# A change to a kernel

A Trainium2 kernel in raw Bass. Each change is traced through the code before it is run; then its result is given, and at the end why.

## The inputs

From the reference program:

~~~python
D_MODEL = 2048
BATCH = 1
SEQ = 256
DEPTH = 1
N_BRANCH = 4
BRANCH_WIDTH = 512
GLA_HEADS = 4
GLA_DK = 64
GLA_DV = 128
GLA_LOWRANK = 16
GLA_NORMALIZER = 16.0
GLA_CHUNK = 64
LRU_WIDTH = 512
LRU_BLOCKS = 4
LRU_BLOCK_DIM = LRU_WIDTH // LRU_BLOCKS
LRU_CONV = 4
LRU_C = 8.0
NSA_HEADS = 4
NSA_DH = 128
NSA_CMP_LEN = 32
NSA_CMP_STRIDE = 16
NSA_SEL_BLOCK = 64
NSA_SEL_TOPK = 16
NSA_WINDOW = 512
NSA_QBLOCK = 128
RWKV_HEADS = 8
RWKV_DH = 64
RWKV_WIDTH = RWKV_HEADS * RWKV_DH
RWKV_W_LORA = 96
RWKV_A_LORA = 96
RWKV_G_LORA = 256
RWKV_SPLITS = (RWKV_WIDTH, RWKV_WIDTH, RWKV_WIDTH, RWKV_W_LORA, RWKV_A_LORA, RWKV_G_LORA)
RWKV_IN = sum(RWKV_SPLITS)
NUM_BUCKETS = 32
MAX_DISTANCE = 128
D_FF = 5632
FFN_CONV = 3
IN_SPLITS = (
    GLA_HEADS * GLA_DK, GLA_HEADS * GLA_DK, GLA_HEADS * GLA_DV, GLA_HEADS * GLA_DV, GLA_LOWRANK,
    LRU_WIDTH, LRU_WIDTH,
    NSA_HEADS * NSA_DH, 6 * NSA_DH, 3 * NSA_HEADS,
    RWKV_IN,
    N_BRANCH * D_MODEL,
)
NEG_BIG = 1e9
def setup_inputs(seed=0):
    out = dict(first_inputs(seed))
    for name, value in second_inputs(seed + 1).items():
        if name != "x":
            out[name + "_2"] = value
    return out
def setup_inputs(seed=0):
    import zlib
    import numpy as np
    out = dict(_drawn_inputs(seed))
    spreads = {}
    factors = {'gla_out_norm': 4.087,
     'lru_b_a': 8.0,
     'lru_b_i': 8.0,
     'nsa_cmp_pos': 3.434,
     'nsa_q_norm': 8.0,
     'nsa_k_norm': 8.0,
     'rwkv_k_k': 8.0,
     'rwkv_k_a': 3.949,
     'rwkv_ln_w': 4.517,
     'rwkv_ln_b': 8.0,
     'ffn_conv_b': 4.5,
     'norm_g_2': 4.515,
     'diff_lam_2': 4.853,
     'diff_subln_g_2': 31.97,
     'final_norm_g_2': 8.094}
    for name, (base, spread) in spreads.items():
        noise = np.random.default_rng([zlib.crc32(name.encode()), seed]).standard_normal(out[name].shape)
        drawn = base * np.exp(spread * noise) if base else spread * noise
        out[name] = __import__('jax').numpy.asarray(drawn.astype(out[name].dtype))
    for name, factor in factors.items():
        out[name] = (out[name] * factor).astype(out[name].dtype)
    return out
~~~

## The kernel

This version passes the check below. Parts that the changes do not touch are left out, as marked.

~~~python
import math
from contextlib import ExitStack
import numpy as np
import concourse.bass as bass
from concourse import mybir
F32 = mybir.dt.float32
F32R = mybir.dt.float32r
ALU = mybir.AluOpType
ACT = mybir.ActivationFunctionType
AX = mybir.AxisListType
P = 128
S = 256
D = 2048
KT = D // P
FF = 5632
FB = FF // P
DOWN_K = 11
DOWN_SLABS = FB // DOWN_K
RING = 4
# ... lines 20 to 29 left out
N_GATES = 64
# ... lines 31 to 34 left out
G_GATES = G_IN_B + N_MIX - 12
G_BRANCH = G_GATES + N_GATES
G_OUT = G_BRANCH + KT
G_UP = G_OUT + KT
G_DOWN = G_UP + 2 * FB
G_IN2 = [G_DOWN + KT * DOWN_SLABS, G_DOWN + KT * DOWN_SLABS + KT + 4]
G_OUT2 = [G_IN2[0] + KT, G_IN2[1] + KT]
G_END = G_OUT2[1] + 4
# ... lines 43 to 48 stand in the diff
    return DOWN_UNITS if G_DOWN <= g < G_IN2[0] else (4, 4, 4, 4)
def units(g):
    n = 4 * (min(g, G_DOWN) - G_SPLIT)
    if g > G_DOWN:
        n += 3 * (min(g, G_IN2[0]) - G_DOWN)
# ... lines 54 to 57 left out
COLS = {}
# ... lines 59 to 73 left out
C_ID, C_ONES, C_BLK, C_STRICT, C_INCL, C_LEVEL, C_RESET = 0, 128, 256, 384, 512, 640, 1408
N_CONST1 = 1664
C2_R64, C2_R32, C2_COS64, C2_SIN64, C2_COS32, C2_SIN32 = 0, 128, 256, 512, 768, 1024
C2_CAUSAL, C2_DIL, C2_STRICT, C2_BEFORE = 1280, 1536, 1792, 2048
N_CONST2 = 2304
def build(nc, xT, cols, small, const1, const2, bucket, flip, w_mix, w_cmp, w_gate, w_branch, w_out, w_up, w_down,
          w_in2, w_out2, bias_scratch, out):
    ctx = ExitStack()
    with ctx:
        def sb(name, shape):
            return ctx.enter_context(nc.sbuf_tensor(name, shape, F32))
        signals = {}
        def sig(name):
            if name not in signals:
                signals[name] = ctx.enter_context(nc.semaphore(name))
            return signals[name]
        ring = sb("ring", [P, RING, KT, P])
        x_sb = sb("x_sb", [P, KT, S])
# ... lines 92 to 101 left out
        Q = nc.alloc_sbuf_tensor_at("Q", [P, 15872], F32, offset=z_base + 4 * 8192)
# ... lines 103 to 106 left out
        m_hi, m_lo = halves("merged", 24576, 28672, KT)
        h_hi, h_lo = halves("normed", 0, 4096, KT)
        a_hi, a_lo = halves("ffn_act", 8192, 8192 + FB * S, FB)
        w_hi, w_lo = halves("weights", 32768, 34816, UNITS, 512)
        py_hi, py_lo = halves("attn_out", 24064, 25088, 4)
        stream = ctx.enter_context(nc.psum_tensor("stream", [P, 2, 512], F32))
        M = ctx.enter_context(nc.psum_tensor("M", [P, 6, 512], F32))
        ident = c1[:, C_ID:C_ID + P]
        ones = c1[:, C_ONES:C_ONES + P]
        blk64 = c1[:, C_BLK:C_BLK + P]
# ... lines 117 to 134 left out
        def bank(a, n=1):
            return M[:, a:a + n, :].rearrange("p a b -> p (a b)")
# ... lines 137 to 182 left out
        def c2(a, n):
            return W[:, 1536 + a:1536 + a + n]
        def q_at(a, n):
            return Q[:, a:a + n]
        def p_blocks(b, n=1):
            return q_at(S * b, S * n)
        p_probs = [q_at(4096, 1024), q_at(5120, 2048)]
        p_probT, p_vtok = q_at(7168, 1536), q_at(8704, 512)
        p_o, p_sq, p_tmp = q_at(11264, 1024), q_at(12288, 512), q_at(12800, 3072)
        p_stat = q_at(10240, 96)
        def prob(t):
            return two_tiles(q_at(4096, 1536), t)
        def prob_maps(maps, t):
            return p_probs[t].rearrange("p (m s) -> p m s", m=8) if maps == 8 else prob(t)
        def logit_banks(rows, t):
            if rows == 4:
                return [M[:, 0, :], M[:, 1, :], stream[:, 0, :], stream[:, 1, :]] if t == 0 else \
                    [M[:, 2 + i, :] for i in range(4)]
            return [M[:, 1, :], M[:, 3, :]] if t == 0 else [M[:, 4, :], M[:, 5, :]]
        def am(hd):
            return 2 * (hd % 2) + hd // 2
# ... lines 204 to 206 left out
        def stick_z(t):
            return two_tiles(q_at(4096, 1536), t)
# ... lines 209 to 212 left out
        def diff_tmp(t):
            return two_tiles(p_tmp[:, 0:1536], t)
# ... lines 215 to 221 left out
        up_bank = [stream[:, 0, 0:S], stream[:, 1, 0:S], M[:, 2, 0:S], M[:, 3, 0:S]]
        r_y2, r_ssum = g_at(11264, 1024), w_at(0, 256).rearrange("p (j i) -> p j i", j=4)
        written = {}
        def nth(name):
            written[name] = written.get(name, 0) + 1
            return written[name]
        def fill(g, it=0):
# ... lines 229 to 231 left out
        def unit(g, j, it=0, step=RING):
            return units(g) + j + (units(g + step) - units(g)) * it
        def slab_done(g, it=0, step=RING):
            return UNITS + unit(g, len(unit_tiles(g)), it, step)
# ... lines 236 to 326 left out
        def _(pe):
            mm = nc.tensor.matmul
            def block_sum(dst, src, w):
                n = src.shape[1]
                for a in range(0, n, 512):
                    last = mm(dst[:, a:min(a + 512, n)], w, src[:, a:min(a + 512, n)], start=True, stop=True)
                return last
# ... lines 334 to 639 left out
            def rwkv_norm():
                pe.wait_ge(sig("rw_ycopy"), 4)
                block_sum(bank(0, 2), r_y, blk64).then_inc(sig("rw_mean"), 1)
                gate_halves(3)
# ... lines 644 to 707 stand in the diff
            project(G_IN_A + 4, 4, 2)
# ... lines 709 to 747 left out
                    gate_halves(CHUNK_HALVES[c])
# ... lines 749 to 758 stand in the diff
                    for i in range(n):
                        if ready is not None:
# ... lines 761 to 809 stand in the diff
                    if part == 0:
# ... lines 811 to 839 stand in the diff
            f = nc.scalar.activation
            def norm_root(k):
                act.wait_ge(sig("norm_sum"), k + 1)
                f(rs[:, :], M[:, 0, 0:S], ACT.Sqrt, bias=eps_col, scale=1.0 / D).then_inc(sig("root_ready"), 1)
            def copy_blocks(g0, e0, n, dst, e_dst, name="block_out", ahead=0):
                def one(u, it):
                    act.wait_ge(sig("slab_done"), g0 + u + 1 + RING * it)
                    nc.scalar.copy(dst[:, bass.ds(S * (e_dst + u) + S * RING * it, S)]
                                   if not isinstance(it, int) else dst[:, S * (e_dst + u):S * (e_dst + u + 1)],
                                   stream[:, (e0 + u) % 2, 0:S]).then_inc(sig(name), 1)
# ... lines 850 to 858 left out
            def gate_halves(n):
                for _ in range(n):
                    e, part = halves_run[0] // 2, halves_run[0] % 2
# ... lines 862 to 890 left out
            def nsa_exp(t):
# ... lines 892 to 896 left out
                for a in range(2):
                    for hd in range(4):
                        m = 4 + 4 * a + hd
                        pm = pr[:, a, hd, 0:P * (t + 1)]
# ... lines 901 to 911 left out
            def lru():
# ... lines 913 to 919 left out
                for j in range(4):
                    last = f(l_a[:, S * j:S * (j + 1)], bank(0, 2)[:, S * j:S * (j + 1)], ACT.Sigmoid,
                             bias=col("b_a", j))
# ... lines 923 to 1010 left out
            def rwkv_norm():
                act.wait_ge(sig("rw_centred"), 1)
                f(r_tmp, r_y, ACT.Square).then_inc(sig("rw_ysq"), 1)
                gate_halves(3)
# ... lines 1015 to 1055 stand in the diff
            f(W[:, 0:4096], x_sb[:, :, :].rearrange("p k t -> p (k t)"), ACT.Square).then_inc(sig("x_squares"), 1)
            norm_root(0)
# ... lines 1058 to 1096 left out
            def hi(g, it=0, step=RING, then=None):
                act.wait_ge(slot_in(g), fill(g) + 4 * step * it)
                k = 0
                for j, n in enumerate(unit_tiles(g)):
                    act.wait_ge(sig("unit_done"), unit(g, j, it, step) + 1)
                    u = (units(g) + j) % UNITS
                    nc.scalar.copy(w_hi[:, u, 0:P * n], ring[:, g % RING, k:k + n, :].rearrange("p k f -> p (k f)")) \
                        .then_inc(sig("hi_ready"), 1)
                    if then:
                        then(j)
                    k += n
            def norm_hi(k):
                for n in range(KT):
                    act.wait_ge(sig("norm_tmp"), KT * (k - 1) + n + 1)
# ... lines 1111 to 1116 stand in the diff
                hi(G_SPLIT + u + 1, it)
                act.wait_ge(sig("unit_done"), slab_done(G_SPLIT + u, it))
                a = S * (MIX_GATES + u)
                f(G[:, bass.ds(a + S * 4 * it, S)], stream[:, (e0 + u) % 2, 0:S], ACT.Sigmoid) \
                    .then_inc(sig("block_out"), 1)
            late_gate(0, 0)
            act.wait_ge(sig("moving_split"), 4)
            for q in range(4):
                nc.scalar.copy(y2_hi[:, 4 * q:4 * q + 4, :], y_sb[:, 4 * q:4 * q + 4, :]).then_inc(sig("moving_hi"), 1)
# ... lines 1126 to 1149 left out
            def tap(i, p):
                act.wait_ge(sig("unit_done"), slab_done(G_UP + 1) + 8 * i)
                act.wait_ge(sig("ffn_act"), i + 1)
                for v in range(2):
                    f(ffn_buf[:, p, v, :], up_bank[2 * p + v], ACT.Identity,
                      bias=cv[:, bass.ds(i + COLS["fconv_b"][0] + FB * v, 1)],
                      scale=cv[:, bass.ds(i + COLS["fconv_w"][0] + 2 * 2 * FB + FB * v, 1)]) \
# ... lines 1157 to 1160 left out
            def up(i, p, it=0, peel=None):
                first = i if peel is not None else 2 + p
# ... lines 1163 to 1177 left out
            with act.Fori(0, KT // 2 - 1) as it:
                for u in range(8):
                    hi(G_DOWN + u + 1, it, 8)
            for u in range(8 * (KT // 2 - 1), 8 * (KT // 2)):
                hi(G_DOWN + u + 1)
# ... lines 1183 to 1202 stand in the diff
        @block.vector
        def _(dve):
            v = nc.vector
            def norm_apply(k, gain, dst):
                dve.wait_ge(sig("root_ready"), ROOT["norm", k])
# ... lines 1208 to 1224 left out
            def lo(g, it=0, step=RING, then=None):
                k = 0
                for j, n in enumerate(unit_tiles(g)):
                    dve.wait_ge(sig("hi_ready"), unit(g, j, it, step) + 1)
                    u = (units(g) + j) % UNITS
                    v.tensor_tensor(w_lo[:, u, 0:P * n], ring[:, g % RING, k:k + n, :].rearrange("p k f -> p (k f)"),
                                    w_hi[:, u, 0:P * n].bitcast(F32), ALU.subtract).then_inc(sig("lo_ready"), 1)
                    if then:
                        then(j)
                    k += n
# ... lines 1235 to 1265 left out
            def nsa_softmax(t):
                pr = n_prob.rearrange("p (a h s) -> p a h s", a=2, h=4)
                scale = P ** -0.5
# ... lines 1269 to 1504 left out
            def rwkv_chunk(c):
                cb = 64 * (c % 2)
                rows = slice(cb, cb + 64)
# ... lines 1508 to 1528 left out
            def rwkv_norm():
# ... lines 1530 to 1547 left out
                v.tensor_tensor(r_y, r_y, r_bonus, ALU.add).then_inc(sig("dve_step"), 1)
                dve.wait_ge(sig("dve_step"), nth("dve_step"))
# ... lines 1550 to 1561 stand in the diff
                        dve.wait_ge(sig("const2_in"), 16)
                    v.tensor_tensor(tmp.rearrange("p (b t) -> p b t", b=4),
                                    bank(0, 2).rearrange("p (b t) -> p b t", b=4), over(c2(sn, S), 4), ALU.mult)
                    v.tensor_tensor(qv, qv, over(c2(cs, S), 4), ALU.mult).then_inc(sig("dve_step"), 1)
# ... lines 1566 to 1580 stand in the diff
                                                          ALU.mult, ALU.add)
                        last.then_inc(sig("dve_step"), 1)
                        dve.wait_ge(sig("dve_step"), nth("dve_step"))
                        v.tensor_reduce(p_stat[:, maps * t:maps * (t + 1)], pm, AX.X, ALU.max, negate=True) \
                            .then_inc(sig("at_max"), 1)
                        dve.wait_ge(sig("at_max"), nth("at_max"))
                    else:
# ... lines 1588 to 1599 stand in the diff
                        dve.wait_ge(sig("dve_step"), nth("dve_step"))
                        v.tensor_scalar(l, l, -LAMBDA_INIT, None, ALU.add).then_inc(sig("dve_step"), 1)
                        dve.wait_ge(sig("dve_step"), nth("dve_step"))
                        odd = inv.rearrange("p (m i j) -> p m i j", i=2, j=2)[:, :, 1, :]
                        v.tensor_scalar(odd, odd, l, None, ALU.mult).then_inc(sig("dve_step"), 1)
                        dve.wait_ge(sig("dve_step"), nth("dve_step"))
# ... lines 1606 to 1625 stand in the diff
                        w = P * (t + 1)
                        z, sp_ = stick_z(t), stick_s(t)
                        v.scalar_tensor_tensor(sp_, z, 0.0, sp_, ALU.max, ALU.add).then_inc(sig("dve_step"), 1)
# ... lines 1629 to 1638 left out
                        dve.wait_ge(sig("dve_step"), nth("dve_step"))
# ... lines 1640 to 1649 stand in the diff
                    v.tensor_scalar(p_sq, p_sq, col("subln"), 1.0 - LAMBDA_INIT, ALU.mult, ALU.mult) \
                        .then_inc(sig("dve_step"), 1)
                    dve.wait_ge(sig("dve_step"), nth("dve_step"))
                    v.tensor_tensor(p_sq, p_sq, gate, ALU.mult).then_inc(sig("dve_step"), 1)
                    dve.wait_ge(sig("dve_step"), nth("dve_step"))
                    v.tensor_tensor(y, M[:, 3, :], p_sq, ALU.mult).then_inc(sig("at_y"), 1)
                    dve.wait_ge(sig("at_y"), nth("at_y"))
                else:
                    dve.wait_ge(sig("at_o"), t0 + 1)
                    v.tensor_tensor(y, M[:, 3, :], gate, ALU.mult).then_inc(sig("at_y"), 1)
                    dve.wait_ge(sig("at_y"), nth("at_y"))
                yv = y.rearrange("p (k t) -> p k t", k=2)
                v.tensor_copy(py_hi[:, 2 * half:2 * half + 2, :], yv).then_inc(sig("dve_step"), 1)
# ... lines 1663 to 1668 stand in the diff
            v.memset(tiny[:, 21:22], 64e-5)
            v.memset(tiny[:, 22:23], 1.0).then_inc(sig("tiny_set"), 1)
            v.memset(tiny[:, 80:81], 0.0).then_inc(sig("merge_read"), 2)
            v.memset(tiny[:, 81:82], 0.0).then_inc(sig("res_add"), 2)
# ... lines 1673 to 1675 left out
            v.memset(tiny[:, 85:86], 0.0).then_inc(sig("unit_done"), UNITS)
# ... lines 1677 to 1769 left out
            def up(i, p, it=0, peel=None):
                first = i if peel is not None else 2 + p
# ... lines 1772 to 1800 left out
            for i in range(2):
# ... lines 1802 to 1804 left out
                v.tensor_reduce(tiny[:, 24 + i:25 + i], lt, AX.X, ALU.add) \
                    .then_inc(sig("lam_dot" if i else "dve_step"), 1)
                dve.wait_ge(sig("lam_dot" if i else "dve_step"), nth("lam_dot" if i else "dve_step"))
# ... lines 1808 to 1826 stand in the diff
                else:
                    norm_apply(4, "final", o_sb)
def _constants():
    i = np.arange(P)
# ... lines 1831 to 1842 left out
    c2 = np.zeros((P, N_CONST2), np.float32)
    tok = np.arange(S)
    for width, at_r, at_c, at_s in ((64, C2_R64, C2_COS64, C2_SIN64), (32, C2_R32, C2_COS32, C2_SIN32)):
        half = width // 2
        for p in range(P):
            first = p % width < half
# ... lines 1849 to 1868 left out
def _slabs(w, kt):
    n = w.shape[1] // P
    return np.ascontiguousarray(w.reshape(kt, P, n, P).transpose(2, 1, 0, 3))
def kernel(**inputs):
# ... lines 1873 to 1887 left out
    for b, lo, hi in ((B_KV, 3088, 3856), (B_Q, 2576, 3088), (B_LX, 1552, 2576), (B_GQ, 0, 1536),
                      (B_R, 3868, 5404), (B_XW, 5404, 5500), (B_XA, 5500, 5596), (B_XG, 5596, 5852)):
# ... lines 1890 to 1892 left out
    parts = {
# ... lines 1894 to 1901 left out
        "subln": np.tile(a["diff_subln_g_2"].reshape(-1), 2)[:, None], "pos": a["nsa_cmp_pos"][0].T,
# ... lines 1903 to 1919 left out
    c1, c2, bucket = _constants()
    up = _slabs(a["ffn_up"][0], KT)
# ... lines 1922 to 1928 stand in the diff
        "flip": np.ascontiguousarray(np.eye(P, dtype=np.float32)[::-1]),
        "w_mix": _slabs(wm, KT),
        "w_cmp": np.concatenate([a[n][0].reshape(2, KT, P, P).transpose(0, 2, 1, 3)
# ... lines 1932 to 1938 stand in the diff
    for name, x in arrays.items():
        x = np.ascontiguousarray(x)
        arrays[name] = x
        args[name] = nc.dram_tensor(name, x.shape, _mybir.dt.from_np(x.dtype), kind="ExternalInput").ap()
# ... lines 1943 to 1947 left out
~~~

## The check

Each version is built for the chip and then run in the instruction-level simulator with its race detector on. The run must end, and the outputs must be finite and agree with the reference within bounds. A version can fail by a data race, a semaphore race, a deadlock, NaN or inf, wrong values, a read of memory that it has not written, or a refusal by the build. The simulator fills memory that was never written with NaN and refuses most reads of bytes that still belong to an earlier tile.

## Change 1, to the kernel above

~~~diff
--- before.py
+++ after.py
@@ -43,6 +43,8 @@
 MIX_GATES = 36
 G_SPLIT = G_GATES + MIX_GATES
 UNITS = 4
+ATTENTIONS = (0, 1, 3, 2)
+MORE = ((2, 1, 2, 1, 2), (0, 0, 2, 0, 0), (2, 1, 4, 1, 0), (0, 0, 2, 0, 0))
 CHUNK_HALVES = (2, 3, 2, 2)
 DOWN_UNITS = (4, 4, 3)
 def unit_tiles(g):
@@ -644,64 +646,6 @@
                 pe.wait_ge(sig("rw_ysq"), 1)
                 block_sum(bank(2, 2), r_tmp, blk64).then_inc(sig("rw_var"), 1)
                 gate_halves(4)
-            def attention(layer, half):
-                t0 = 2 * layer + half
-                q, k, v = p_blocks(8 * half, 2), p_blocks(8 * half + 2, 2), p_blocks(8 * half + 4, 2)
-                pe.wait_ge(sig("block2_out"), 16 * layer + 8 * half + 6)
-                if t0:
-                    pe.wait_ge(sig("at_y"), t0)
-                if t0 != 3:
-                    rot = c2(C2_R64 if layer == 0 else C2_R32, P)
-                    if t0 == 0:
-                        pe.wait_ge(sig("const2_in"), 16)
-                    for a in range(2):
-                        last = mm(M[:, a, :], rot, p_blocks(8 * half + 2 * a, 2), start=True, stop=True)
-                    last.then_inc(sig("at_rot"), 1)
-                for j in range(2):
-                    for st in range(2):
-                        last = nc.tensor.transpose(M[:, 2, S * st + P * j:S * st + P * (j + 1)],
-                                                   v[:, S * j + P * st:S * j + P * (st + 1)], ident)
-                last.then_inc(sig("at_vT"), 1)
-                pe.wait_ge(sig("at_vtok"), t0 + 1)
-                pe.wait_ge(sig("at_qk"), min(t0 + 1, 3))
-                rows = 4 if t0 == 2 else 2
-                kd = P // rows
-                if t0 == 2:
-                    pe.wait_ge(sig("block2_out"), 2 * KT)
-                for t in range(2):
-                    w = P * (t + 1)
-                    for i in range(rows):
-                        lo = kd * i
-                        for j in range(2):
-                            last = mm(logit_banks(rows, t)[i][:, w * j:w * (j + 1)],
-                                      q[lo:lo + kd, S * j + P * t:S * j + P * (t + 1)],
-                                      k[lo:lo + kd, S * j:S * j + w], start=True, stop=True)
-                    last.then_inc(sig("at_logits"), 1)
-                if t0 == 3:
-                    pe.wait_ge(sig("stick_exp"), 1)
-                else:
-                    pe.wait_ge(sig("at_prob"), t0 + 1)
-                for t in range(2):
-                    for hd in range(4):
-                        for st in range(t + 1):
-                            n = 4 * t + hd * (t + 1) + st
-                            src = diff_tmp(t) if t0 == 2 else prob(t)
-                            last = nc.tensor.transpose(bank(0, 3)[:, P * n:P * (n + 1)],
-                                                       src[:, am(hd), P * st:P * (st + 1)], ident)
-                last.then_inc(sig("at_turned"), 1)
-                pe.wait_ge(sig("at_PT"), t0 + 1)
-                for t in range(2):
-                    for hd in range(4):
-                        lo, j = 64 * (hd % 2), hd // 2
-                        o = M[lo:lo + 64, 3, S * j + P * t:S * j + P * (t + 1)]
-                        for st in range(t + 1):
-                            n = 4 * t + hd * (t + 1) + st
-                            last = mm(o, p_vtok[:, S * st + 64 * hd:S * st + 64 * hd + 64],
-                                      p_probT[:, P * n:P * (n + 1)], start=st == 0, stop=st == t)
-                last.then_inc(sig("at_o"), 1)
-                if t0 == 2:
-                    pe.wait_ge(sig("at_osq"), 1)
-                    block_sum(M[:, 4, :], p_sq, blk64).then_inc(sig("at_oss"), 1)
             pe.wait_ge(sig("const1_in"), 16)
             norm_sum(0)
             project(G_IN_A, 0, 1, ("h_ready", 0))
@@ -749,10 +693,12 @@
             rwkv_norm()
             assert halves_run[0] == 2 * MIX_GATES
             def split_slab(g, out_ap, hi, lo, it=0, step=RING, start=True, stop=True, ready=None,
-                           moving=None):
+                           moving=None, free=None):
                 k, tiles = 0, unit_tiles(g)
                 for j, n in enumerate(tiles):
                     pe.wait_ge(sig("lo_ready"), unit(g, j, it, step) + 1)
+                    if free is not None:
+                        free(j)
                     if moving is not None:
                         pe.wait_ge(sig(moving[0]), moving[1] + moving[2] * j)
                     u = units(g) + j
@@ -761,49 +707,140 @@
                             pe.wait_ge(sig("h_ready"), ready + k + 1)
                         whi, wlo = w_hi[:, u % UNITS, P * i:P * (i + 1)], w_lo[:, u % UNITS, P * i:P * (i + 1)]
                         first, end = start(j, i), stop(j, i)
-                        mm(out_ap(j), whi, hi(k), start=first, stop=False)
-                        mm(out_ap(j), whi, lo(k), start=False, stop=False)
-                        last = mm(out_ap(j), wlo, hi(k), start=False, stop=end)
+                        mm(out_ap(j, i), whi, hi(k), start=first, stop=False)
+                        mm(out_ap(j, i), whi, lo(k), start=False, stop=False)
+                        last = mm(out_ap(j, i), wlo, hi(k), start=False, stop=end)
                         k += 1
                     last.then_inc(sig("unit_done"), 1)
             def whole(g):
                 n = len(unit_tiles(g))
                 return {"start": lambda j, i: j == 0 and i == 0,
                         "stop": lambda j, i: j == n - 1 and i == unit_tiles(g)[-1] - 1}
+            def nh(k):
+                return h_hi[:, k, :]
+            def nl(k):
+                return h_lo[:, k, :]
+            steps = [0]
+            def more(n):
+                for _ in range(n):
+                    layer, e = divmod(steps[0], KT + 4)
+                    if e < KT:
+                        if layer or e >= 2:
+                            pe.wait_ge(sig("block2_out"), 16 * layer + e - 1)
+                        split_slab(G_IN2[layer] + e, lambda j, i: stream[:, e % 2, 0:S], nh, nl,
+                                   ready=KT * (2 + layer) if e == 0 else None, **whole(G_UP))
+                    else:
+                        half, part = divmod(e - KT, 2)
+                        def free(j):
+                            n = 4 * part + j
+                            if n >= 2 and half == 0:
+                                pe.wait_ge(sig("out_half"), 8 * layer + n - 1)
+                            if n < 2 and half == 1:
+                                pe.wait_ge(sig("out_half"), 8 * layer + 7 + n)
+                            if n >= 2 and half == 1:
+                                pe.wait_ge(sig("res_add"), 2 + KT * (2 + layer) + 2 * (n - 1))
+                        split_slab(G_OUT2[layer] + e - KT, lambda j, i: stream[:, j % 2, S * (i // 2):S * (i // 2 + 1)],
+                                   lambda k: py_hi[:, 2 * half + k % 2, :], lambda k: py_lo[:, 2 * half + k % 2, :],
+                                   start=lambda j, i: i % 2 == 0, stop=lambda j, i: i % 2 == 1, free=free,
+                                   moving=("moving_split", 8 + 2 * layer + half + 1, 0))
+                    steps[0] += 1
+            def attention(layer, half):
+                t0 = 2 * layer + half
+                kind = ATTENTIONS[t0]
+                more(MORE[t0][0])
+                q, k, v = p_blocks(8 * half, 2), p_blocks(8 * half + 2, 2), p_blocks(8 * half + 4, 2)
+                pe.wait_ge(sig("block2_out"), 16 * layer + 8 * half + 6)
+                if t0:
+                    pe.wait_ge(sig("at_y"), t0)
+                if kind != 3:
+                    rot = c2(C2_R64 if layer == 0 else C2_R32, P)
+                    if t0 == 0:
+                        pe.wait_ge(sig("const2_in"), 16)
+                    for a in range(2):
+                        last = mm(M[:, a, :], rot, p_blocks(8 * half + 2 * a, 2), start=True, stop=True)
+                    last.then_inc(sig("at_rot"), 1)
+                more(MORE[t0][1])
+                for j in range(2):
+                    for st in range(2):
+                        last = nc.tensor.transpose(M[:, 2, S * st + P * j:S * st + P * (j + 1)],
+                                                   v[:, S * j + P * st:S * j + P * (st + 1)], ident)
+                last.then_inc(sig("at_vT"), 1)
+                pe.wait_ge(sig("at_vtok"), t0 + 1)
+                if kind != 3:
+                    pe.wait_ge(sig("at_qk"), kind + 1)
+                rows = 4 if kind == 2 else 2
+                kd = P // rows
+                if kind == 2:
+                    pe.wait_ge(sig("block2_out"), 2 * KT)
+                for t in range(2):
+                    w = P * (t + 1)
+                    for i in range(rows):
+                        lo = kd * i
+                        for j in range(2):
+                            last = mm(logit_banks(rows, t)[i][:, w * j:w * (j + 1)],
+                                      q[lo:lo + kd, S * j + P * t:S * j + P * (t + 1)],
+                                      k[lo:lo + kd, S * j:S * j + w], start=True, stop=True)
+                    last.then_inc(sig("at_logits"), 1)
+                if kind == 2:
+                    pe.wait_ge(sig("at_max"), 6)
+                more(MORE[t0][2])
+                if kind == 3:
+                    pe.wait_ge(sig("stick_exp"), 1)
+                else:
+                    pe.wait_ge(sig("at_prob"), kind + 1)
+                for t in range(2):
+                    for hd in range(4):
+                        for st in range(t + 1):
+                            n = 4 * t + hd * (t + 1) + st
+                            src = diff_tmp(t) if kind == 2 else prob(t)
+                            last = nc.tensor.transpose(bank(0, 3)[:, P * n:P * (n + 1)],
+                                                       src[:, am(hd), P * st:P * (st + 1)], ident)
+                last.then_inc(sig("at_turned"), 1)
+                more(MORE[t0][3])
+                pe.wait_ge(sig("at_PT"), t0 + 1)
+                for t in range(2):
+                    for hd in range(4):
+                        lo, j = 64 * (hd % 2), hd // 2
+                        o = M[lo:lo + 64, 3, S * j + P * t:S * j + P * (t + 1)]
+                        for st in range(t + 1):
+                            n = 4 * t + hd * (t + 1) + st
+                            last = mm(o, p_vtok[:, S * st + 64 * hd:S * st + 64 * hd + 64],
+                                      p_probT[:, P * n:P * (n + 1)], start=st == 0, stop=st == t)
+                last.then_inc(sig("at_o"), 1)
+                more(MORE[t0][4])
+                if kind == 2:
+                    pe.wait_ge(sig("at_osq"), 1)
+                    block_sum(M[:, 4, :], p_sq, blk64).then_inc(sig("at_oss"), 1)
             each = {"start": lambda j, i: i == 0, "stop": lambda j, i: i == 3}
             e0 = N_MIX + MIX_GATES
             with pe.Fori(0, (N_GATES - MIX_GATES) // 4) as it:
                 for u in range(4):
                     pe.wait_ge(sig("block_out"), e0 + u - 1 + 4 * it)
-                    split_slab(G_SPLIT + u, lambda j: stream[:, (e0 + u) % 2, 0:S], lambda k: m_hi[:, k, :],
+                    split_slab(G_SPLIT + u, lambda j, i: stream[:, (e0 + u) % 2, 0:S], lambda k: m_hi[:, k, :],
                                lambda k: m_lo[:, k, :], it, moving=("moving_split", 1, 1), **whole(G_SPLIT))
             pe.wait_ge(sig("moving_split"), 8)
             with pe.Fori(0, KT // 4) as it:
                 for u in range(4):
                     pe.wait_ge(sig("merge_read"), u + 1 + 4 * it)
-                    split_slab(G_BRANCH + u, lambda j: bank(2 * (u % 2), 2)[:, S * j:S * (j + 1)],
+                    split_slab(G_BRANCH + u, lambda j, i: bank(2 * (u % 2), 2)[:, S * j:S * (j + 1)],
                                lambda k: y2_hi[:, k, :], lambda k: y2_lo[:, k, :], it, **each)
             with pe.Fori(0, KT // 4) as it:
                 for u in range(4):
                     pe.wait_ge(sig("res_add"), u + 1 + 4 * it)
-                    split_slab(G_OUT + u, lambda j: stream[:, u % 2, 0:S], lambda k: m_hi[:, k, :],
+                    split_slab(G_OUT + u, lambda j, i: stream[:, u % 2, 0:S], lambda k: m_hi[:, k, :],
                                lambda k: m_lo[:, k, :], it, moving=("merged", 4, 4), **whole(G_OUT))
             norm_sum(1)
-            def nh(k):
-                return h_hi[:, k, :]
-            def nl(k):
-                return h_lo[:, k, :]
             def up(u, it, ready=None):
                 if u % 2 == 0:
                     pe.wait_ge(sig("up_read"), 2 * it + u // 2 + 1)
-                split_slab(G_UP + u, lambda j: up_bank[u % 4], nh, nl, it, ready=ready, **whole(G_UP))
+                split_slab(G_UP + u, lambda j, i: up_bank[u % 4], nh, nl, it, ready=ready, **whole(G_UP))
             up(0, 0, KT)
             for u in range(1, 4):
                 up(u, 0)
             with pe.Fori(0, FB // 2 - 1) as it:
                 for u in range(4):
                     pe.wait_ge(sig("up_read"), 2 * it + u // 2 + 3)
-                    split_slab(G_UP + 4 + u, lambda j: up_bank[u], nh, nl, it, **whole(G_UP))
+                    split_slab(G_UP + 4 + u, lambda j, i: up_bank[u], nh, nl, it, **whole(G_UP))
             with pe.Fori(0, KT // 2) as it:
                 for u in range(8):
                     n, part = u // 4, u % 4
@@ -811,29 +848,16 @@
                         pe.wait_ge(sig("res_add"), KT + 1 + n + 2 * it)
                     if n == 0:
                         pe.wait_ge(sig("ffn_act"), DOWN_K * (part + 1) + 2)
-                    split_slab(G_DOWN + u, lambda j: stream[:, n, 0:S], lambda k: a_hi[:, DOWN_K * part + k, :],
+                    split_slab(G_DOWN + u, lambda j, i: stream[:, n, 0:S], lambda k: a_hi[:, DOWN_K * part + k, :],
                                lambda k: a_lo[:, DOWN_K * part + k, :], it, 8,
                                start=lambda j, i: part == 0 and j == 0 and i == 0,
                                stop=lambda j, i: part == 3 and j == 2 and i == 2)
             norm_sum(2)
             for layer in range(2):
-                for e in range(4):
-                    if layer or e >= 2:
-                        pe.wait_ge(sig("block2_out"), 16 * layer + e - 1)
-                    split_slab(G_IN2[layer] + e, lambda j: stream[:, e % 2, 0:S], nh, nl,
-                               ready=KT * (2 + layer) if e == 0 else None, **whole(G_UP))
-                with pe.Fori(0, KT // 4 - 1) as it:
-                    for e in range(4):
-                        pe.wait_ge(sig("block2_out"), 16 * layer + e + 3 + 4 * it)
-                        split_slab(G_IN2[layer] + 4 + e, lambda j: stream[:, e % 2, 0:S], nh, nl, it, **whole(G_UP))
+                more(8)
                 attention(layer, 0)
                 attention(layer, 1)
-                pe.wait_ge(sig("moving_split"), 8 + 2 * layer + 2)
-                for s in range(4):
-                    if s >= 2:
-                        pe.wait_ge(sig("res_add"), 2 + 2 * KT + KT * layer + 4 * (s - 1))
-                    split_slab(G_OUT2[layer] + s, lambda j: bank(2 * (s % 2), 2)[:, S * j:S * (j + 1)],
-                               lambda k: py_hi[:, k % 4, :], lambda k: py_lo[:, k % 4, :], **each)
+                more(2)
                 norm_sum(3 + layer)
         @block.scalar
         def _(act):
@@ -1015,41 +1039,6 @@
                 act.wait_ge(sig("rw_var"), 1)
                 f(r_tmp, bank(2, 2), ACT.Sqrt, bias=gn_col, scale=1.0 / 64).then_inc(sig("root_ready"), 1)
                 gate_halves(4)
-            def attention(layer, half):
-                t0 = 2 * layer + half
-                if half == 0:
-                    act.wait_ge(sig("block2_out"), 16 * layer + 16)
-                act.wait_ge(sig("at_vT"), t0 + 1)
-                nc.scalar.copy(p_vtok, M[:, 2, :]).then_inc(sig("at_vtok"), 1)
-                gate = p_blocks(8 * half + 6, 2)
-                f(gate, gate, ACT.Silu).then_inc(sig("at_silu"), 1)
-                if t0 < 3:
-                    maps = 8 if t0 == 2 else 4
-                    for t in range(2):
-                        act.wait_ge(sig("at_max"), 2 * t0 + t + 1)
-                        pm = prob_maps(maps, t)
-                        for m in range(maps):
-                            i = maps * t + m
-                            last = f(pm[:, m, :], pm[:, m, :], ACT.Exp, bias=p_stat[:, i:i + 1],
-                                     accum_out=p_stat[:, 32 + i:33 + i])
-                        last.then_inc(sig("at_exp"), 1)
-                else:
-                    z = q_at(4096, 1536)
-                    act.wait_ge(sig("at_z"), 2)
-                    f(p_tmp[:, 0:1536], z, ACT.Abs).then_inc(sig("act_step"), 1)
-                    act.wait_ge(sig("act_step"), nth("act_step"))
-                    f(p_tmp[:, 0:1536], p_tmp[:, 0:1536], ACT.Exp, scale=-1.0).then_inc(sig("act_step"), 1)
-                    act.wait_ge(sig("act_step"), nth("act_step"))
-                    f(p_tmp[:, 0:1536], p_tmp[:, 0:1536], ACT.Ln, bias=1.0).then_inc(sig("stick_ln"), 1)
-                    act.wait_ge(sig("stick_log"), 1)
-                    f(z, z, ACT.Exp).then_inc(sig("stick_exp"), 1)
-                act.wait_ge(sig("at_turned"), t0 + 1)
-                nc.scalar.copy(p_probT, bank(0, 3)).then_inc(sig("at_PT"), 1)
-                if t0 == 2:
-                    act.wait_ge(sig("at_o"), 3)
-                    f(p_sq, M[:, 3, :], ACT.Square).then_inc(sig("at_osq"), 1)
-                    act.wait_ge(sig("at_oss"), 1)
-                    f(p_sq, M[:, 4, :], ACT.Sqrt, bias=eps_col, scale=1.0 / 64).then_inc(sig("root_ready"), 1)
             eps_col, gn_col = tiny[:, 20:21], tiny[:, 21:22]
             act.wait_ge(sig("x_in"), 16)
             act.wait_ge(sig("tiny_set"), 1)
@@ -1111,6 +1100,62 @@
                     nc.scalar.copy(h_hi[:, n, :], norm_tmp[:, n % 4, :]).then_inc(sig("norm_hi"), 1)
             def h_hi4(q):
                 nc.scalar.copy(m_hi[:, 4 * q:4 * q + 4, :], h_sb[:, 4 * q:4 * q + 4, :]).then_inc(sig("moving_hi"), 1)
+            steps = [0]
+            def more(n, also=None):
+                for _ in range(n):
+                    layer, e = divmod(steps[0], KT + 4)
+                    g = G_IN2[layer] + e
+                    if g + 1 < G_END:
+                        hi(g + 1, then=lambda j: also[j]() if also and j in also else None)
+                    if e < KT:
+                        act.wait_ge(sig("unit_done"), slab_done(g))
+                        nc.scalar.copy(Q[:, S * e:S * (e + 1)], stream[:, e % 2, 0:S]).then_inc(sig("block2_out"), 1)
+                    steps[0] += 1
+            def attention(layer, half):
+                t0 = 2 * layer + half
+                kind = ATTENTIONS[t0]
+                more(MORE[t0][0] + MORE[t0][1])
+                act.wait_ge(sig("block2_out"), 16 * layer + 8 * half + 8)
+                act.wait_ge(sig("at_vT"), t0 + 1)
+                nc.scalar.copy(p_vtok, M[:, 2, :]).then_inc(sig("at_vtok"), 1)
+                gate = p_blocks(8 * half + 6, 2)
+                f(gate, gate, ACT.Silu).then_inc(sig("at_silu"), 1)
+                if kind != 3:
+                    def exps(t):
+                        maps = 8 if kind == 2 else 4
+                        act.wait_ge(sig("at_max"), 2 * kind + t + 1)
+                        pm = prob_maps(maps, t)
+                        for m in range(maps):
+                            i = maps * t + m
+                            last = f(pm[:, m, :], pm[:, m, :], ACT.Exp, bias=p_stat[:, i:i + 1],
+                                     accum_out=p_stat[:, 32 + i:33 + i])
+                        last.then_inc(sig("at_exp"), 1)
+                    more(1, {0: lambda: exps(0), 2: lambda: exps(1)})
+                    more(MORE[t0][2] - 1)
+                else:
+                    z = q_at(4096, 1536)
+                    def absolute():
+                        act.wait_ge(sig("at_z"), 2)
+                        f(p_tmp[:, 0:1536], z, ACT.Abs).then_inc(sig("act_step"), 1)
+                    def exponential():
+                        act.wait_ge(sig("act_step"), nth("act_step"))
+                        f(p_tmp[:, 0:1536], p_tmp[:, 0:1536], ACT.Exp, scale=-1.0).then_inc(sig("act_step"), 1)
+                    def logarithm():
+                        act.wait_ge(sig("act_step"), nth("act_step"))
+                        f(p_tmp[:, 0:1536], p_tmp[:, 0:1536], ACT.Ln, bias=1.0).then_inc(sig("stick_ln"), 1)
+                    more(1, {0: absolute, 1: exponential, 2: logarithm})
+                    more(MORE[t0][2] - 2)
+                    act.wait_ge(sig("stick_log"), 1)
+                    f(z, z, ACT.Exp).then_inc(sig("stick_exp"), 1)
+                    more(1)
+                act.wait_ge(sig("at_turned"), t0 + 1)
+                nc.scalar.copy(p_probT, bank(0, 3)).then_inc(sig("at_PT"), 1)
+                more(MORE[t0][3] + MORE[t0][4])
+                if kind == 2:
+                    act.wait_ge(sig("at_o"), t0 + 1)
+                    f(p_sq, M[:, 3, :], ACT.Square).then_inc(sig("at_osq"), 1)
+                    act.wait_ge(sig("at_oss"), 1)
+                    f(p_sq, M[:, 4, :], ACT.Sqrt, bias=eps_col, scale=1.0 / 64).then_inc(sig("root_ready"), 1)
             hi(G_SPLIT, then=h_hi4)
             e0 = N_MIX + MIX_GATES
             def late_gate(u, it):
@@ -1183,20 +1228,13 @@
             norm_root(2)
             norm_hi(2)
             for layer in range(2):
-                with act.Fori(0, KT // 4) as it:
-                    for e in range(4):
-                        hi(G_IN2[layer] + e + 1, it)
-                        act.wait_ge(sig("unit_done"), slab_done(G_IN2[layer] + e, it))
-                        nc.scalar.copy(Q[:, bass.ds(S * e + 4 * S * it, S)], stream[:, e % 2, 0:S]) \
-                            .then_inc(sig("block2_out"), 1)
+                more(8)
                 if layer == 1:
                     act.wait_ge(sig("lam_dot"), 1)
                     f(tiny[:, 24:26], tiny[:, 24:26], ACT.Exp).then_inc(sig("lam_exp"), 1)
                 attention(layer, 0)
                 attention(layer, 1)
-                for s in range(4):
-                    if layer == 0 or s < 3:
-                        hi(G_OUT2[layer] + s + 1)
+                more(2)
                 norm_root(3 + layer)
                 if layer == 0:
                     norm_hi(3)
@@ -1550,12 +1588,40 @@
                 v.tensor_tensor(y_sb[:, 12:16, :].rearrange("p k t -> p (k t)"), r_y, r_g, ALU.mult) \
                     .then_inc(sig("rwkv_y"), 1)
                 dve.wait_ge(sig("rwkv_y"), nth("rwkv_y"))
+            steps = [0]
+            def more(n):
+                for _ in range(n):
+                    layer, e = divmod(steps[0], KT + 4)
+                    g = G_IN2[layer] + e
+                    half, part = divmod(e - KT, 2)
+                    def add(j):
+                        n0 = 8 * part + 2 * j
+                        dve.wait_ge(sig("unit_done"), UNITS + unit(g, j) + 1)
+                        if half == 0:
+                            v.tensor_tensor(x_sb[:, n0:n0 + 2, :], x_sb[:, n0:n0 + 2, :],
+                                            stream[:, j % 2, :].rearrange("p (b t) -> p b t", b=2), ALU.add) \
+                                .then_inc(sig("out_half"), 1)
+                            return
+                        if j == 0 and part == 0:
+                            dve.wait_ge(sig("out_half"), 8 * layer + 8)
+                        for b in range(2):
+                            v.tensor_tensor(x_sb[:, n0 + b, :], x_sb[:, n0 + b, :],
+                                            stream[:, j % 2, S * b:S * (b + 1)], ALU.add) \
+                                .then_inc(sig("res_add"), 1)
+                    if g + 1 < G_END:
+                        lo(g + 1, then=add if e >= KT else None)
+                    else:
+                        for j in range(4):
+                            add(j)
+                    steps[0] += 1
             def attention(layer, half):
                 t0 = 2 * layer + half
+                kind = ATTENTIONS[t0]
+                more(MORE[t0][0])
                 q = p_blocks(8 * half, 4)
                 qv = q.rearrange("p (b t) -> p b t", b=4)
-                if t0 < 3:
-                    dve.wait_ge(sig("at_rot"), t0 + 1)
+                if kind != 3:
+                    dve.wait_ge(sig("at_rot"), kind + 1)
                     cs, sn = (C2_COS64, C2_SIN64) if layer == 0 else (C2_COS32, C2_SIN32)
                     tmp = p_tmp[:, 0:1024]
                     if t0 == 0:
@@ -1566,15 +1632,16 @@
                     dve.wait_ge(sig("dve_step"), nth("dve_step"))
                     v.tensor_tensor(q, q, tmp, ALU.add).then_inc(sig("at_qk"), 1)
                     dve.wait_ge(sig("at_qk"), nth("at_qk"))
-                maps = 8 if t0 == 2 else 4
-                scale = 32.0 ** -0.5 if t0 == 2 else 64.0 ** -0.5
+                more(MORE[t0][1])
+                maps = 8 if kind == 2 else 4
+                scale = 32.0 ** -0.5 if kind == 2 else 64.0 ** -0.5
                 for t in range(2):
                     w = P * (t + 1)
                     dve.wait_ge(sig("at_logits"), 2 * t0 + t + 1)
-                    pm = prob_maps(maps, t) if t0 < 3 else stick_z(t)
+                    pm = prob_maps(maps, t) if kind != 3 else stick_z(t)
                     rows = maps // 2
                     ps = [b[:, 0:2 * w].rearrange("p (j s) -> p j s", j=2) for b in logit_banks(rows, t)]
-                    if t0 < 3:
+                    if kind != 3:
                         mask = c2(C2_DIL if t0 == 0 else C2_CAUSAL, S)[:, S - w:S]
                         for i in range(rows):
                             last = v.scalar_tensor_tensor(pm[:, 2 * i:2 * i + 2, :], ps[i], scale, over(mask, 2),
@@ -1588,12 +1655,13 @@
                         v.tensor_scalar(pm[:, 0:2, :], ps[0], scale, None, ALU.mult)
                         v.tensor_scalar(pm[:, 2:4, :], ps[1], scale, None, ALU.mult).then_inc(sig("at_z"), 1)
                         dve.wait_ge(sig("at_z"), nth("at_z"))
-                if t0 < 3:
-                    dve.wait_ge(sig("at_exp"), 2 * t0 + 2)
+                more(1)
+                if kind != 3:
+                    dve.wait_ge(sig("at_exp"), 2 * kind + 2)
                     inv = p_stat[:, 64:64 + 2 * maps]
                     v.reciprocal(inv, p_stat[:, 32:32 + 2 * maps]).then_inc(sig("dve_step"), 1)
                     dve.wait_ge(sig("dve_step"), nth("dve_step"))
-                    if t0 == 2:
+                    if kind == 2:
                         dve.wait_ge(sig("lam_exp"), 1)
                         l = tiny[:, 26:27]
                         v.tensor_tensor(l, tiny[:, 25:26], tiny[:, 24:25], ALU.subtract).then_inc(sig("dve_step"), 1)
@@ -1606,20 +1674,21 @@
                     for t in range(2):
                         pm = prob_maps(maps, t)
                         ins = v.tensor_tensor(pm, pm, spread(inv[:, maps * t:maps * (t + 1)], P * (t + 1)), ALU.mult)
-                        if t0 != 2:
+                        if kind != 2:
                             if t == 1:
                                 ins.then_inc(sig("at_prob"), 1)
                                 dve.wait_ge(sig("at_prob"), nth("at_prob"))
                         else:
                             ins.then_inc(sig("dve_step"), 1)
                             dve.wait_ge(sig("dve_step"), nth("dve_step"))
-                    if t0 == 2:
+                    if kind == 2:
                         for t in range(2):
                             pm = p_probs[t].rearrange("p (h i n) -> p h i n", h=2, i=2)
                             v.tensor_tensor(diff_tmp(t).rearrange("p (h j) s -> p h (j s)", h=2),
                                             pm[:, :, 0, :], pm[:, :, 1, :], ALU.add) \
                                                 .then_inc(sig("at_prob" if t == 1 else "dve_step"), 1)
                             dve.wait_ge(sig("at_prob" if t == 1 else "dve_step"), nth("at_prob" if t == 1 else "dve_step"))
+                    more(MORE[t0][2] - 1)
                 else:
                     dve.wait_ge(sig("stick_ln"), 1)
                     for t in range(2):
@@ -1640,10 +1709,12 @@
                         v.tensor_tensor(z, z, over(c2(C2_STRICT, S)[:, S - w:S], 4), ALU.add) \
                             .then_inc(sig("stick_log" if t == 1 else "dve_step"), 1)
                         dve.wait_ge(sig("stick_log" if t == 1 else "dve_step"), nth("stick_log" if t == 1 else "dve_step"))
+                        more(1 if t == 0 else MORE[t0][2] - 2)
+                more(MORE[t0][3])
                 y = p_tmp[:, 2048 + 512 * (t0 % 2):2560 + 512 * (t0 % 2)]
                 gate = p_blocks(8 * half + 6, 2)
                 dve.wait_ge(sig("at_silu"), t0 + 1)
-                if t0 == 2:
+                if kind == 2:
                     dve.wait_ge(sig("root_ready"), ROOT["at_oroot"])
                     v.reciprocal(p_sq, p_sq).then_inc(sig("dve_step"), 1)
                     dve.wait_ge(sig("dve_step"), nth("dve_step"))
@@ -1663,6 +1734,7 @@
                 dve.wait_ge(sig("dve_step"), nth("dve_step"))
                 v.tensor_tensor(py_lo[:, 2 * half:2 * half + 2, :], yv, py_hi[:, 2 * half:2 * half + 2, :].bitcast(F32),
                                 ALU.subtract).then_inc(sig("moving_split"), 1)
+                more(MORE[t0][4])
             v.memset(tiny[:, 0:96], 0.0).then_inc(sig("dve_step"), 1)
             dve.wait_ge(sig("dve_step"), nth("dve_step"))
             v.memset(tiny[:, 20:21], EPS)
@@ -1808,19 +1880,10 @@
             v.memset(ones_row, 1.0).then_inc(sig("dve_step"), 1)
             dve.wait_ge(sig("dve_step"), nth("dve_step"))
             for layer in range(2):
-                with dve.Fori(0, KT // 4) as it:
-                    for e in range(4):
-                        lo(G_IN2[layer] + e + 1, it)
+                more(8)
                 attention(layer, 0)
                 attention(layer, 1)
-                for s in range(4):
-                    if layer == 0 or s < 3:
-                        lo(G_OUT2[layer] + s + 1)
-                    dve.wait_ge(sig("unit_done"), slab_done(G_OUT2[layer] + s))
-                    for n in range(4):
-                        v.tensor_tensor(x_sb[:, 4 * s + n, :], x_sb[:, 4 * s + n, :],
-                                        bank(2 * (s % 2), 2)[:, S * n:S * (n + 1)], ALU.add) \
-                            .then_inc(sig("res_add"), 1)
+                more(2)
                 dve.wait_ge(sig("res_add"), 2 + KT * (3 + layer))
                 if layer == 0:
                     norm_split(3, "norm2_1")
@@ -1922,7 +1985,10 @@
     up = up.reshape(2, FB, P, KT, P).transpose(1, 0, 2, 3, 4).reshape(2 * FB, P, KT, P)
     down = _slabs(a["ffn_down"][0], FB).reshape(KT, P, DOWN_SLABS, DOWN_K, P).transpose(0, 2, 1, 3, 4)
     branch = a["w_branch"][0].reshape(4, 4, P, KT, P).transpose(3, 2, 0, 1, 4).reshape(KT, P, KT, P)
-    out2 = a["w_out_2"].reshape(2, 4, P, 4, 4, P).transpose(0, 3, 2, 4, 1, 5).reshape(8, P, KT, P)
+    order = np.array([[0, 1], [1, 0]])
+    out2 = a["w_out_2"].reshape(2, 2, 2, P, 2, 8, P)
+    out2 = np.stack([out2[n][order[n]] for n in range(2)]).transpose(0, 1, 4, 3, 5, 2, 6).reshape(8, P, KT, P)
+    in2 = [_slabs(a["w_in_2"][n], KT).reshape(2, 8, P, KT, P)[order[n]].reshape(KT, P, KT, P) for n in range(2)]
     arrays = {
         "xT": a["x"][0].T.reshape(KT, P, S).transpose(1, 0, 2),
         "cols": cols, "small": small, "const1": c1, "const2": c2, "bucket": bucket,
@@ -1932,7 +1998,7 @@
                                  for n in ("nsa_cmp_k1", "nsa_cmp_v1")]),
         "w_gate": _slabs(w[:, 5852:], KT), "w_branch": branch, "w_out": _slabs(a["w_out"][0], KT),
         "w_up": up, "w_down": down.reshape(KT * DOWN_SLABS, P, DOWN_K, P),
-        "w_in2": np.concatenate([_slabs(a["w_in_2"][n], KT) for n in range(2)]), "w_out2": out2,
+        "w_in2": np.concatenate(in2), "w_out2": out2,
     }
     nc = _bacc.Bacc("TRN2", target_bir_lowering=False, num_devices=1)
     args = {}
~~~

### Trace

**Step 1. The diff in order.**
- Constants: `ATTENTIONS`, `MORE`.
- PE: `attention` moves after `split_slab`; `out_ap` takes `(j, i)`; `free` hook; `more` interleaves 20 steps per layer (16 input slabs, 4 output slabs). Output accumulates in `stream`, with a new semaphore `out_half`.
- ACT: `more` with `also` hooks; `attention` moves; `Fori` becomes unrolled steps.
- DVE: `more` with `add` on `x_sb`; kinds replace `t0`.
- Host: `out2`, `in2` reordered so layer 1 runs kind 3 in half 0 and kind 2 in half 1.

**Step 2. Do the step counts agree?** The rows of `MORE` sum to 8, 2, 8, 2. Each layer runs 8 + 8 + 2 + 2 = 20 = KT + 4.
- ACT, t0=0: 3 + 1 + 1 + 3 = 8. t0=2: 3 + 1 + 2 + 1 + 1 = 8. t0=1 and 3: 1 + 1.
- DVE, t0=0: 2 + 1 + 1 + 1 + 1 + 2 = 8. t0=2: 2 + 1 + 1 + (1 + 2) + 1 + 0 = 8. t0=1 and 3: 1 + 1.

G_IN2[1] = G_IN2[0] + 20, so step 19 of layer 0 prepares slab 0 of layer 1. The last step has g+1 = G_END; ACT skips `hi`, and DVE takes the `for j in range(4)` adds.

**Step 3. Do the kind-indexed semaphores match?** The order of kinds is 0, 1, 3, 2. `at_rot`, `at_qk` and `at_prob` are incremented by kinds 0, 1, 2 only, giving 1, 2, 3 = kind + 1. `at_max` and `at_exp` reach 2, 4, 6, as `2 * kind + t + 1` and `2 * kind + 2` ask. `at_logits`, `at_vT`, `at_turned`, `at_PT`, `at_silu`, `at_o` and `at_y` count every attention and keep t0. ACT's `at_o` wait for kind 2 becomes `t0 + 1` = 4. `at_oroot` still falls between norms 3 and 4.

**Step 4. Host layout.** `out2` before transposing is (layer, half, kb, row, part, n8, col). `transpose(0, 1, 4, 3, 5, 2, 6)` gives slab 2·half+part and tile k = 2·n8 + kb. The kernel uses unit j = k//4 and i = k%4: column block 2j + i//2, moving operand `k % 2` = kb. DVE adds to `n0 = 8 * part + 2 * j`, two blocks. These agree. `in2` swaps the eight-block halves of layer 1, matching kind 3 in half 0. The output rows swap likewise. The mask at t0=0 remains dilated, and both other masked kinds take causal.

**Step 5. Two accumulation groups in one stream bank?** Each output unit does i=0,1 into columns 0:256, then i=2,3 into 256:512. The second `start` clears the whole bank's written bits, but the first group already ended at i=1. The Trainium skill (PSUM) says only bits are cleared, not data, so the first half survives and is read correctly.

**Step 6. Is a stream bank freed before reuse?** Input step e waits for `block2_out` of 16·layer + e − 1, hence block e−2 is copied. For half 0, unit n≥2 waits `8 * layer + n - 1`: unit n−2 added. Units 0 and 1 carry no wait, yet in layer 0 banks 0 and 1 last held e=14 and e=15. At t0=1 the PE's direct wait is only 14. However, PE waits `at_vtok` 2 first, and ACT raises it after `block2_out` 16·0 + 8 + 8 = 16. That closes layer 0. In layer 1, kind 2 waits `2 * KT` directly.
Half 1, n=0 and 1: `out_half` 7 and 8, the adds of units 6 and 7. For n≥2: `res_add` base is 2 + 16 + 16 = 34 in layer 0, plus 2 per unit, so 34 + 2(n−1) means unit n−2 is finished. The final count is 34 + 16 = 50 = 2 + KT·3.
At layer 1, e=0 the `ready` value KT·3 follows the norm, which follows all adds.

**Step 7. Do kind 2's logits collide with stream use?** `logit_banks(4, 0)` uses stream 0 and 1. All 32 input blocks were copied, and no output unit of layer 1 has run by then. Before output units, PE waits `at_max` 6, which DVE raises after reading both logit sets. For t=1, banks 2 to 5: `at_vtok` 4 frees 2, `at_y` 3 frees 3, and kind 3's DVE reads of 4 and 5 precede `stick_exp`. No collision.

**Step 8. Deadlock at t0=0?** PE runs e=8, 9, rot, e=10, vT, logits, e=11, 12. ACT runs 8 to 10, then vtok. DVE runs 8, 9, qk, 10, logits. ACT step 11: `hi(12)` unit 0 needs PE unit (11,0), whose `lo` came from DVE step 10. `exps(0)` needs `at_max` 1, raised before DVE's `more(1)`. That step makes `lo(12)` as ACT delivers it. PE step 12 then proceeds, and DVE's remaining step follows `at_prob`. After turning, PE e=13 precedes `at_PT`; its `lo(13)` came from DVE step 12. `at_o` precedes e=14, 15, so DVE's y is not starved.

**Step 9. Deadlock at t0=1?** ACT step 16 needs PE output unit 0, allowed by `moving_split` 9 from t0=0. PE unit 2 needs `out_half` 1. DVE produces it inside `lo(17)`, after unit 0 of `hi(17)`, which precedes `exps(0)`. ACT's unit 2 follows, then `exps(1)`, whose `at_max` was already raised. DVE finishes `lo(17)` after unit 3, then waits `at_exp`. PE units 4 to 7 use the adds of DVE step 17, after `at_prob`. It advances.

**Step 10. Deadlock in kind 3?** PE runs steps 11 to 14 before `stick_exp`. ACT runs step 11 with Abs, Exp, Ln, then 12 and 13, then waits `stick_log`. DVE runs 11, waits `stick_ln`, t=0, step 12, t=1, raises `stick_log`, then 13 and 14. ACT's 13 does not need `lo(14)`, but it does need PE step 13, fed by `lo(13)` from DVE step 12. That one is before `stick_log`, so the chain moves. ACT step 14 follows the exponential and feeds DVE step 14's `lo(15)`. No cycle.

**Step 11. Kind 2's tail and hazards on x_sb.** Steps 16 and 17 need `moving_split` 11, raised by t0=2; steps 18 and 19 need 12, raised by t0=3. Half 1's first add waits `out_half` 8·layer + 8, so same-engine read-after-write on `x_sb` is fenced, as the Trainium skill on VectorE requires. Each add has one PSUM and one SBUF input, legal.

**Step 12. Q overlap.** During half 0, ACT writes blocks 8 to 15, columns 2048 to 4095; attention scratch begins at 4096. `py_hi` half 1 and the half 0 that PE reads are disjoint. Kind 3 uses `p_tmp[:, 0:1536]`; y lies at 2048 or above. Lines 209 to 212, where `stick_s` stands, are left out, so its exact range is unchecked.

**Step 13. Names.** Every visible `split_slab` caller has the two-argument lambda. `nh` and `nl` are defined before first use. `nth` in the ACT hooks is evaluated when called, in issue order.

**Step 14. Weighing.** No printed line yields a fault. The riskiest access is output unit 0 overwriting stream bank 0 after e=14; `act.wait_ge(sig("block2_out"), 16 * layer + 8 * half + 8)` ahead of `at_vtok` closes it. The residual doubt is the unprinted stick scratch. The forecast is a pass.

Verdict before the run: it passes the check (chance of passing: 82 in 100).

### Result

The version passed the check.

## Why change 1 passed

A near version deadlocked:

~~~text
DeadlockException: Deadlock detected!
simulate(): machine quiescent with 25 timeline(s) still parked — deadlock:
  core 0 I-10684: parked on SemWait { wait: SyncWait { sync_type: semaphore, id: 238, ant_name: Some("hi_ready"), wait_mode: sem_ge_imm, wait_value: Some(855), wait_reg: None }, receive_overhead_ns: 7 }
  core 0 I-5785: parked on SemWait { wait: SyncWait { sync_type: semaphore, id: 208, ant_name: Some("out_half"), wait_mode: sem_ge_imm, wait_value: Some(1), wait_reg: None }, receive_overhead_ns: 12 }
[cut]
~~~

From that version to this one:

~~~diff
--- before.py
+++ after.py
@@ -1594,22 +1594,24 @@
                     layer, e = divmod(steps[0], KT + 4)
                     g = G_IN2[layer] + e
+                    half, part = divmod(e - KT, 2)
+                    def add(j):
+                        n0 = 8 * part + 2 * j
+                        dve.wait_ge(sig("unit_done"), UNITS + unit(g, j) + 1)
+                        if half == 0:
+                            v.tensor_tensor(x_sb[:, n0:n0 + 2, :], x_sb[:, n0:n0 + 2, :],
+                                            stream[:, j % 2, :].rearrange("p (b t) -> p b t", b=2), ALU.add) \
+                                .then_inc(sig("out_half"), 1)
+                            return
+                        if j == 0 and part == 0:
+                            dve.wait_ge(sig("out_half"), 8 * layer + 8)
+                        for b in range(2):
+                            v.tensor_tensor(x_sb[:, n0 + b, :], x_sb[:, n0 + b, :],
+                                            stream[:, j % 2, S * b:S * (b + 1)], ALU.add) \
+                                .then_inc(sig("res_add"), 1)
                     if g + 1 < G_END:
-                        lo(g + 1)
-                    if e >= KT:
-                        half, part = divmod(e - KT, 2)
+                        lo(g + 1, then=add if e >= KT else None)
+                    else:
                         for j in range(4):
-                            n0 = 8 * part + 2 * j
-                            dve.wait_ge(sig("unit_done"), UNITS + unit(g, j) + 1)
-                            if half == 0:
-                                v.tensor_tensor(x_sb[:, n0:n0 + 2, :], x_sb[:, n0:n0 + 2, :],
-                                                stream[:, j % 2, :].rearrange("p (b t) -> p b t", b=2), ALU.add) \
-                                    .then_inc(sig("out_half"), 1)
-                            else:
-                                if j == 0 and part == 0:
-                                    dve.wait_ge(sig("out_half"), 8 * layer + 8)
-                                for b in range(2):
-                                    v.tensor_tensor(x_sb[:, n0 + b, :], x_sb[:, n0 + b, :],
-                                                    stream[:, j % 2, S * b:S * (b + 1)], ALU.add) \
-                                        .then_inc(sig("res_add"), 1)
+                            add(j)
                     steps[0] += 1
             def attention(layer, half):
~~~

The place most easily broken is the first output slab of layer 0. PE's `free` makes unit 2 wait on `8 * layer + n - 1` = 1 of `out_half`, because unit 2 reuses the stream bank of unit 0. ACT's `hi(g + 1)` waits `unit_done` for `unit(g, j, it, step) + 1`; with the initial `UNITS` = 4 increments, its unit 2 needs PE's unit 2 of slab g.

In the near version DVE ran a plain `lo(g + 1)` over all four units before any add. Its unit 2 waits for ACT's unit 2, which waits for PE's unit 2, which waits for an add DVE has not reached. The message shows two sides: `hi_ready` 855, which is unit 854, and `out_half` 1. Slabs here start at multiples of four units, since the down slabs contribute 3 × 64 = 192, so 854 is unit 2. The ids do not name engines; DVE and PE are likely, from who waits on those semaphores.

Now `lo(g + 1, then=add if e >= KT else None)` adds unit 0 straight after splitting unit 0 of the next slab, which needs only PE's unit 0. The rule comes from the code's waits; the message confirms the two parked ones.

On a chip. No chip run of this version is shown, and a pass in the simulator leaves that open.

The trace in hindsight. Step 9 decided it: "DVE produces it inside `lo(17)`, after unit 0" is the order that the near version lacked. One clause there is false: "PE units 4 to 7 use the adds of DVE step 17". Units 4 and 5 wait `out_half` 3 and 4, supplied by step 16; only units 6 and 7 wait 5 and 6, which step 17 supplies. The conclusion stands. Step 14 named the reuse of stream bank 0 as the riskiest access instead of this cycle, though step 6 closes it correctly. Step 3's order of `at_oroot` stands in ACT's printed calls, but the count in `ROOT` that DVE waits for is left out. Step 12's doubt about `stick_s` also rested on left-out lines; the simulator run settles it for this check only.

To carry over. When one engine both prepares the next slab and frees the banks of the present one, check for each unit that its preparation does not wait on a matmul that itself waits on a later free in that engine's order.
